# A change to a kernel

A Trainium2 kernel in Tile. Each change is traced through the code before it is run; then its result is given, and at the end why.

## The inputs

From the reference program:

~~~python
D_MODEL = 1024
BATCH = 1
SEQ = 512
DEPTH = 2
N_MIXERS = 2
N_DIFF_LAYERS = (DEPTH + 1) // 2
N_SWA_LAYERS = DEPTH // 2
DIFF_HEADS = 8
DIFF_HEAD_DIM = D_MODEL // DIFF_HEADS // 2
DIFF_Q_BLOCK = 128
SWA_Q_HEADS = 16
SWA_KV_HEADS = 4
SWA_GROUP = SWA_Q_HEADS // SWA_KV_HEADS
SWA_HEAD_DIM = D_MODEL // SWA_Q_HEADS
WINDOW = 128
SWA_BLOCK = WINDOW
ROPE_DIM = 64
ROPE_THETA = 10000.0
D_FF = 2816
CONV_WIDTH = 3
PLE_DIM = 256
EPS = 1e-6
DEPTH_2 = 1
CONV_CH = D_MODEL // 2
CONV_WIDTH_2 = 31
N_HEADS = 8
HEAD_DIM = 64
ATTN_WIDTH = N_HEADS * HEAD_DIM
D_FF_2 = ((8 * D_MODEL // 3 + 255) // 256) * 256
Q_BLOCK = 128
COL_SIZES = (2 * CONV_CH,
             ATTN_WIDTH,
             ATTN_WIDTH,
             ATTN_WIDTH,
             N_HEADS,
             D_MODEL,
             D_MODEL)
IN_COLS = sum(COL_SIZES)
COL_SPLITS = tuple(int(s) for s in np.cumsum(COL_SIZES)[:-1])
_drawn_inputs = setup_inputs
def setup_inputs(seed=0):
    out = dict(first_inputs(seed))
    for name, value in second_inputs(seed + 1).items():
        if name != "x":
            out[name + "_2"] = value
    return out
def setup_inputs(seed=0):
    import zlib
    import numpy as np
    out = dict(_drawn_inputs(seed))
    spreads = {}
    factors = {'ple_norm': 5.292,
     'swa_sinks': 8.0,
     'ffn_conv_b': 3.106,
     'g_mix_2': 5.589,
     'b_dw_2': 4.161,
     'g_conv_ln_2': 22.287,
     'b_conv_ln_2': 23.206,
     'g_q_2': 8.0,
     'g_k_2': 8.0,
     'g_ffn_2': 10.949}
    for name, (base, spread) in spreads.items():
        noise = np.random.default_rng([zlib.crc32(name.encode()), seed]).standard_normal(out[name].shape)
        drawn = base * np.exp(spread * noise) if base else spread * noise
        out[name] = __import__('jax').numpy.asarray(drawn.astype(out[name].dtype))
    for name, factor in factors.items():
        out[name] = (out[name] * factor).astype(out[name].dtype)
    return out
~~~

## The kernel

This version passes the check below. Parts that the changes do not touch are left out, as marked.

~~~python
import math
from collections import deque
from contextlib import ExitStack
from itertools import chain, cycle, islice
import numpy as np
import concourse.bass as bass
import concourse.tile as tile
from concourse import mybir
F32 = mybir.dt.float32
F32R = mybir.dt.float32r
I32 = mybir.dt.int32
AF = mybir.ActivationFunctionType
ALU = mybir.AluOpType
AX = mybir.AxisListType
PSUM = bass.MemoryType.PSUM
P = 128
D = 1024
T = 512
KD = D // P
DFF = 2816
NF = DFF // P
FCH = (11, 11)
ACC = 2
SC = 3
EPS = 1e-6
# ... lines 26 to 51 left out
def build(tc, nc, a, out, stop=99, dbg=None):
    c = Ctx()
    es = ExitStack()
    cp = es.enter_context(tc.tile_pool(name="cp", bufs=1))
    hp = es.enter_context(tc.tile_pool(name="hp", bufs=1))
    wp = es.enter_context(tc.tile_pool(name="wp", bufs=3))
    xp = es.enter_context(tc.tile_pool(name="xp", bufs=16))
    fp = es.enter_context(tc.tile_pool(name="fp", bufs=3))
    sm = es.enter_context(tc.tile_pool(name="sm", bufs=4))
    acc = es.enter_context(tc.tile_pool(name="acc", bufs=ACC, space=PSUM))
    att = es.enter_context(tc.tile_pool(name="att", bufs=2, space=PSUM))
    V, S, G, TE, Q = nc.vector, nc.scalar, nc.gpsimd, nc.tensor, nc.sync
    sp = cp.tile([P, _SPW], F32, name="sp")
    cn = cp.tile([P, 641], F32, name="cn")
    onesf = cp.tile([P, P], F32, name="onesf")
    onesr = cp.tile([P, P], F32R, name="onesr")
    epsc = cp.tile([P, 1], F32, name="epsc")
    Q.dma_start(out=sp, in_=a["sp"])
    Q.dma_start(out=cn, in_=a["cn"])
# ... lines 71 to 77 left out
    def spc(name, i=0, n=1):
        o, w = _SP[name]
        return sp[:, o + i : o + i + n]
    def rd(t):
        return t.bitcast(F32)
# ... lines 83 to 86 left out
    def act(**kw):
        name = SETS[kw["func"]]
        if aset["name"] != name:
            ld = S.preload_act_table_set(name)
            for u in aset["users"]:
                tc.add_manual_dep(ld.ins, u, nosync, reason="tables in order")
            aset.update(name=name, load=ld.ins.name, users=[])
        i = S.activation(**kw)
        tc.add_manual_dep(i.ins, aset["load"], nosync, reason="tables in order")
        aset["users"].append(i.ins.name)
    bg = deque()
    def bg_step(n=4):
        for _ in range(n):
            if bg:
                bg.popleft()()
    lo_eng = [V]
    def wunit(name, idx, n, c0=0):
        raw = wp.tile([P, n], F32, tag="wr", name="wr", bufs=2)
        Q.dma_start(out=raw, in_=a[name][idx][:, c0 : c0 + n])
        hi = wp.tile([P, n], F32R, tag="wh", name="wh")
        lo = wp.tile([P, n], F32R, tag="wl", name="wl")
        S.copy(out=hi, in_=raw)
        lo_eng[0].tensor_tensor(out=lo, in0=raw, in1=rd(hi), op=ALU.subtract)
        return hi, lo
    def split(hi, lo, src, scale=None):
        if scale is None:
            S.copy(out=hi, in_=src)
            V.tensor_tensor(out=lo, in0=src, in1=rd(hi), op=ALU.subtract)
        else:
            S.activation(out=hi, in_=src, func=AF.Copy, scale=scale)
            V.scalar_tensor_tensor(out=lo, in0=src, scalar=scale, in1=rd(hi), op0=ALU.mult, op1=ALU.subtract)
    def mm3(ps, L, R, start, stop):
        (lh, ll), (rh, rl) = L, R
        TE.matmul(ps, lh, rh, start=start, stop=False)
        TE.matmul(ps, lh, rl, start=False, stop=False)
        TE.matmul(ps, ll, rh, start=False, stop=stop)
    def rsqrt_small(v, n):
        y = sm.tile([P, n], F32, tag="rs_y", name="rs_y")
        V.tensor_scalar(out=y.bitcast(I32), in0=v.bitcast(I32), scalar1=-0.5, scalar2=1597463007.0, op0=ALU.mult, op1=ALU.add)
        for _ in range(3):
            t = sm.tile([P, n], F32, tag="rs_t", name="rs_t")
            V.tensor_tensor(out=t, in0=y, in1=y, op=ALU.mult)
            V.scalar_tensor_tensor(out=t, in0=t, scalar=-0.5, in1=v, op0=ALU.mult, op1=ALU.mult)
            y2 = sm.tile([P, n], F32, tag="rs_y", name="rs_y")
            V.scalar_tensor_tensor(out=y2, in0=t, scalar=1.5, in1=y, op0=ALU.add, op1=ALU.mult)
            y = y2
        return y
    def bcast_row(rt, dst):
        r2 = sm.tile([P, 2, 4], F32R, tag="r2", name="r2")
        V.tensor_copy(r2[:, 0], rt)
        V.tensor_tensor(out=r2[:, 1], in0=rt, in1=rd(r2[:, 0]), op=ALU.subtract)
        ps = att.tile([P, T], F32, tag="tp", name="ps_bc")
        for z in range(2):
            dg = fp.tile([P, 4, P], F32R, tag="C", name="dg")
            V.tensor_tensor(
                out=dg,
                in0=ident[:, None, :].to_broadcast([P, 4, P]),
                in1=rd(r2[:, z])[:, :, None].to_broadcast([P, 4, P]),
                op=ALU.mult,
            )
            TE.matmul(ps, onesr, dg.rearrange("p a b -> p (a b)"), start=z == 0, stop=z == 1)
        S.copy(out=dst, in_=ps)
    def token_mean(ss, dst, scale, eps=EPS):
        ps = att.tile([P, 4], F32, tag="tp", name="ps_tm")
        for t in range(4):
            TE.matmul(ps[:, t : t + 1], ss[:, t * P : (t + 1) * P], onesf[:, 0:1], start=True, stop=True)
        V.tensor_scalar(out=dst, in0=ps, scalar1=scale, scalar2=eps, op0=ALU.mult, op1=ALU.add)
# ... lines 154 to 158 left out
        Q.dma_start(out=h[k], in_=a["x"][:, k * T : (k + 1) * T])
    class Quads:
        def __init__(self):
            self.t = []
        def __getitem__(self, k):
            if k // 4 == len(self.t):
                self.t.append([xp.tile([P, 4, T], F32R, tag="X", name="xq", bufs=4) for _ in range(2)])
            return tuple(z[:, k % 4] for z in self.t[k // 4])
    def operand(kind):
        if kind == 1:
            return Quads()
        return [tuple(xp.tile([P, T], F32R, tag=t, name="x" + t, bufs=8) for t in ("O", "V")) for _ in range(KD)]
    class Norm:
# ... lines 172 to 174 left out
        def add(self, k):
# ... lines 176 to 178 left out
            sq = self.ss if k == 0 else fp.tile([P, T], F32, tag="C", name="sq")
# ... lines 180 to 185 left out
        def finish(self):
            v = sm.tile([P, 4], F32, tag="nv", name="nv")
            token_mean(self.ss, v, 1.0 / D)
            self.rt = rsqrt_small(v, 4)
            self.rb = sm.tile([P, T], F32, tag="rb", name="rb", bufs=2)
# ... lines 191 to 193 left out
    def wide(on):
        tags["next"] = cycle(("acc", "sc") if on else ("acc",))
    def bank(shape=(P, T)):
        t = next(tags["next"])
        return (acc if t == "acc" else att).tile(list(shape), F32, tag=t, name="ps_d", bufs=ACC if t == "acc" else SC)
    wide(True)
    def dense(name, idx, x, nk=KD):
        ps = bank()
        npc = -(-nk // KD)
        k0 = 0
        for pc in range(npc):
            n = (nk - k0 + npc - pc - 1) // (npc - pc)
            wh, wl = early.pop((name, idx), None) or wunit(name, idx, n * P, k0 * P)
            for j in range(n):
                k = k0 + j
                mm3(ps, (wh[:, j * P : (j + 1) * P], wl[:, j * P : (j + 1) * P]), x[k], k == 0, k == nk - 1)
            k0 += n
        bg_step()
        return ps
    def tok_major(name, idx, x):
        pss = [bank((P, 2, 256)) for _ in range(2)]
        ws = [wunit(name, idx + u, 1024) for u in range(2)]
        for t in range(4):
            for k in range(KD):
                xs = tuple(z[:, t * P : (t + 1) * P] for z in x[k])
                c0 = k % 4 * 256
                mm3(pss[t // 2][:, t % 2], xs, tuple(w[:, c0 : c0 + 256] for w in ws[k // 4]), k == 0, k == KD - 1)
        bg_step(8)
        return [pss[t // 2][:, t % 2] for t in range(4)]
    def evac_scaled(ps, rb, tag="A"):
        u = fp.tile([P, T], F32, tag=tag, name="u")
        V.tensor_tensor(out=u, in0=ps, in1=rb, op=ALU.mult)
        return u
# ... lines 227 to 234 left out
        pi = fp.tile([P, T], I32, tag="A", name="pi")
        Q.dma_start(out=pi, in_=a["positions"].partition_broadcast(P).rearrange("p a t -> p (a t)"))
        ang = fp.tile([P, T], F32, tag="A", name="ang")
        V.tensor_copy(ang, pi)
        V.tensor_scalar(out=ang, in0=ang, scalar1=invf, scalar2=None, op0=ALU.mult)
# ... lines 240 to 244 left out
            n = fp.tile([P, T], F32, tag="C", name="n")
# ... lines 246 to 248 left out
            r = fp.tile([P, T], F32, tag="B", name="r", bufs=4)
# ... lines 250 to 257 left out
        V.tensor_tensor(out=cs[0], in0=cosT, in1=rb, op=ALU.mult)
        V.tensor_tensor(out=cs[1], in0=sinT, in1=rb, op=ALU.mult)
# ... lines 260 to 262 left out
            t1 = fp.tile([P, T], F32, tag="A", name="t1")
            V.tensor_tensor(out=t1, in0=p0, in1=cs[0], op=ALU.mult)
            t2 = fp.tile([P, T], F32, tag="C", name="t2")
# ... lines 266 to 269 left out
    def rope_split(pool, psA, psB, scale=None, bufs=2):
        hl = pool.tile([P, 4, T], F32R, tag="rt", name="rt", bufs=bufs)
        for ab, t in enumerate(rope(psA, psB)):
            split(hl[:, ab], hl[:, 2 + ab], t, scale)
        return hl
    def q_stack(pool, tag, bufs, hl, j, s):
        st = pool.tile([P, T], F32R, tag=tag, name="qst", bufs=bufs)
        for b in range(2):
            Q.dma_start(out=rd(st[64 * b : 64 * b + 64]), in_=rd(hl[32 * j : 32 * j + 32, 2 * (b ^ s) : 2 * (b ^ s) + 2]))
        return st
    def k_stack(pool, tag, bufs, hl, j, s, kl):
        st = pool.tile([P, T], F32R, tag=tag, name="kst", bufs=bufs)
        for b in range(2):
            Q.dma_start(out=rd(st[64 * b : 64 * b + 64]), in_=rd(hl[32 * j : 32 * j + 32, 0:2]))
        Q.dma_start(out=rd(kl[64 * s : 64 * s + 64]), in_=rd(hl[32 * j : 32 * j + 32, 2:4]))
        return st
    def scores(ps, q, k, kl, s, qc, kc, stop=True):
# ... lines 287 to 292 stand in the diff
        ap = pes.enter_context(tc.tile_pool(name="ap0", bufs=2, reuse_waits="tile"))
        lam = sm.tile([P, 1], F32, tag="lam", name="lam", bufs=1)
        lt = sm.tile([P, 2, 64], F32, tag="lt", name="lt", bufs=1)
        lv = spc("lam", 0, 256).rearrange("p (a b d) -> p a b d", a=2, b=2)
        V.tensor_tensor(out=lt, in0=lv[:, :, 0], in1=lv[:, :, 1], op=ALU.mult)
        l2 = sm.tile([P, 2], F32, tag="l2", name="l2", bufs=1)
        V.tensor_reduce(out=l2, in_=lt, axis=AX.X, op=ALU.add)
# ... lines 300 to 306 stand in the diff
            kl = ap.tile([P, T], F32R, tag="kl", name="klo", bufs=2)
            return [k_stack(ap, "kh", 6, hl, j0 + s, s, kl) for s in range(2)], kl
        def vproj(pair):
            pss = tok_major("w_v0", pair * 2, x)
            vt = []
            for t in range(4):
                hl = xp.tile([P, 2, 256], F32R, tag="V", name="vt", bufs=8)
                split(hl[:, 0], hl[:, 1], pss[t], nm.rt[:, t : t + 1])
                vt.append(hl)
            return vt
        of = {}
        def head(hd, qs, ks, vt):
            po = att.tile([P, T], F32, tag="po", name="ps_o", bufs=1)
            at = None
            for i in range(4):
                nmx = sm.tile([P, 2], F32, tag="nmx", name="nmx")
                sums = sm.tile([P, 2], F32, tag="sums", name="sums")
                ee = []
                for s in range(2):
                    ps = att.tile([P, T], F32, tag="sc", name="ps_s", bufs=SC)
                    scores(ps, qs[s], ks[0][s], ks[1], s, slice(i * P, (i + 1) * P), slice(0, T))
                    V.tensor_reduce(out=nmx[:, s : s + 1], in_=ps, axis=AX.X, op=ALU.max, negate=True)
                    e = fp.tile([P, T], F32, tag="B", name="e", bufs=4)
# ... lines 330 to 334 left out
                S.activation(out=ee[1], in_=ee[1], func=AF.Copy, scale=rec[:, 1:2])
                V.scalar_tensor_tensor(out=ee[0], in0=ee[0], scalar=rec[:, 0:1], in1=ee[1], op0=ALU.mult, op1=ALU.subtract)
                pt = att.tile([P, 4, P], F32, tag="tp", name="ps_t")
                for kb in range(4):
                    TE.transpose(pt[:, kb], ee[0][:, kb * P : (kb + 1) * P], ident)
                if i % 2 == 0:
                    at = [ap.tile([P, 4, 256], F32R, tag="at", name="at", bufs=4) for _ in range(2)]
                qo = slice((i % 2) * P, (i % 2) * P + P)
                split(at[0][:, :, qo], at[1][:, :, qo], pt)
                if i % 2:
                    co = slice((hd % 2) * P, (hd % 2) * P + P)
                    for kb in range(4):
                        mm3(po[:, (i - 1) * P : (i + 1) * P], (vt[kb][:, 0, co], vt[kb][:, 1, co]), (at[0][:, kb], at[1][:, kb]), kb == 0, kb == 3)
                yield
            o = xp.tile([P, T], F32, tag="O", name="o", bufs=8)
            S.copy(out=o, in_=po)
# ... lines 351 to 374 stand in the diff
        def wo_part(k0, k1, m):
            ps = bank()
            wh, wl = wunit("w_o0", m, (k1 - k0) * P, k0 * P)
            for k in range(k0, k1):
                c0 = (k - k0) * P
                mm3(ps, (wh[:, c0 : c0 + P], wl[:, c0 : c0 + P]), ox[k], k == k0, k == k1 - 1)
            V.tensor_tensor(out=h[m], in0=h[m], in1=ps, op=ALU.add)
        pq, pk, vts, qs, ks = {}, {}, {}, {}, {}
        def proj(g, w):
            pa = dense("w_qk0", g * 4 + w * 2, x)
            yield
            pb = dense("w_qk0", g * 4 + w * 2 + 1, x)
            (pk if w else pq)[g] = rope_split(ap, pa, pb, None if w else 0.125)
            yield
        def stacks(g):
            for j in range(2):
# ... lines 391 to 411 left out
        fill = {hd: [] for hd in range(8)}
# ... lines 413 to 419 left out
        for hd in range(8):
            fl = chain(*fill[hd])
# ... lines 422 to 436 left out
        cs[:] = [cosT, sinT]
        for m in range(KD):
            wo_part(6, 8, m)
            nxt.add(m)
        nxt.finish()
    def swa(nm, nxt):
        x = nm.x
        pes = ExitStack()
        ap = pes.enter_context(tc.tile_pool(name="ap1", bufs=1, reuse_waits="tile"))
        hl = rope_split(ap, dense("w_qk1", 8, x), dense("w_qk1", 9, x), None, 1)
        kls = [ap.tile([P, T], F32R, tag="kl", name="klo", bufs=2) for _ in range(2)]
        ks = [k_stack(ap, "kh", 4, hl, j, j % 2, kls[j // 2]) for j in range(4)]
        ox = Quads()
        qs = {}
        def qproj(hk):
            pa = dense("w_qk1", 2 * hk, x)
# ... lines 453 to 459 stand in the diff
            vt = []
            for t in range(4):
                hl = [ap.tile([P, 256], F32R, tag="v", name="v1", bufs=8) for _ in range(2)]
                split(hl[0], hl[1], pss[t], nm.rt[:, t : t + 1])
                vt.append(hl)
            return vt
        def block(hk, n):
            lo_k, hi_k = max(n - 1, 0), min(n + 2, 4)
            w = (hi_k - lo_k) * P
            mo = (lo_k - (n - 1)) * P
            m4 = sm.tile([P, 4], F32, tag="m4", name="m4")
            s4 = sm.tile([P, 4], F32, tag="s4", name="s4")
            n4 = sm.tile([P, 4], F32, tag="n4", name="n4")
            e4 = sm.tile([P, 4], F32, tag="e4", name="e4")
            ee = []
            for g in range(4):
                ps = att.tile([P, 384], F32, tag="sc", name="ps_s", bufs=SC)
                scores(ps[:, :w], qs[hk][g], ks[hk], kls[hk // 2], hk % 2, slice(n * P, (n + 1) * P), slice(lo_k * P, hi_k * P))
                e = (ap if n % 2 else fp).tile([P, 384], F32, tag="e" if n % 2 else "B", name="e", bufs=4)
                V.tensor_tensor_reduce(
                    out=e[:, :w], in0=ps[:, :w], in1=mask[:, mo : mo + w], scale=1.0,
                    scalar=spc("sinks", 4 * hk + g), op0=ALU.add, op1=ALU.max, accum_out=m4[:, g : g + 1],
                )
                ee.append(e)
            V.tensor_scalar(out=n4, in0=m4, scalar1=-1.0, scalar2=None, op0=ALU.mult)
            V.tensor_tensor(out=e4, in0=spc("sinks", 4 * hk, 4), in1=m4, op=ALU.subtract)
            act(out=e4, in_=e4, func=AF.Exp)
            for g in range(4):
                act(out=ee[g][:, :w], in_=ee[g][:, :w], func=AF.Exp, bias=n4[:, g : g + 1], scale=1.0, accum_out=s4[:, g : g + 1])
            V.tensor_tensor(out=s4, in0=s4, in1=e4, op=ALU.add)
# ... lines 490 to 496 stand in the diff
                pt = att.tile([P, T], F32, tag="tp", name="ps_t")
                for g in range(4):
                    TE.transpose(pt[:, g * P : (g + 1) * P], ee[g][:, b * P : (b + 1) * P], ident)
                ah = tuple(ap.tile([P, T], F32R, tag="at", name="at", bufs=4) for _ in range(2))
                split(*ah, pt)
                at.append(ah)
            po = att.tile([64, T], F32, tag="po", name="ps_o", bufs=1)
            for b, ah in enumerate(at):
                vb = tuple(z[:, hk * 64 : hk * 64 + 64] for z in vt[lo_k + b])
                mm3(po, vb, ah, b == 0, b == len(at) - 1)
            par = slice((hk % 2) * 64, (hk % 2) * 64 + 64)
            ox[hk // 2 * 4]
            oh, ol = (z[par, :, n * P : (n + 1) * P] for z in ox.t[hk // 2])
            split(oh, ol, po.rearrange("p (g q) -> p g q", g=4))
            yield
        def wo_part(hf, m):
            ps = bank()
            wh, wl = wunit("w_o1", m, 4 * P, 4 * P * hf)
# ... lines 515 to 520 left out
        for _ in qproj(0):
            pass
        vt = vproj()
        wide(False)
        lo_eng[0] = G
        fill = chain(*(qproj(hk) for hk in range(1, 4)), *(wo_first(m) for m in range(KD)))
        steps = [block(hk, n) for hk in range(4) for n in range(4)]
        late = None
        for i, st in enumerate(steps):
# ... lines 530 to 532 left out
            late = st
# ... lines 534 to 536 left out
        for _ in fill:
# ... lines 538 to 545 left out
    def ffn(nm, up, down, nxt, conv=None, final=None):
        pes = ExitStack()
        gp = pes.enter_context(tc.tile_pool(name="gp", bufs=2, reuse_waits="tile"))
# ... lines 549 to 553 left out
            t = fp.tile([P, T], F32, tag="B", name="t", bufs=4)
# ... lines 555 to 559 left out
        for ch, nf in enumerate(FCH):
            gx = []
            for f in range(f0, f0 + nf):
# ... lines 563 to 566 left out
                hi = gp.tile([P, T], F32R, tag="g", name="gh", bufs=2 * max(FCH))
                lo = gp.tile([P, T], F32R, tag="g", name="gl", bufs=2 * max(FCH))
# ... lines 569 to 582 left out
    def ple(l, nm, nxt):
        pes = ExitStack()
        pp = pes.enter_context(tc.tile_pool(name="pp", bufs=1, reuse_waits="tile"))
        pr = pp.tile([P, 2, T], F32, name="pr")
        Q.dma_start(out=pr.rearrange("p a t -> p (a t)"), in_=a["p"][l])
# ... lines 588 to 591 left out
        for u in range(2):
            raw = pp.tile([P, 2, T], F32, name=f"ppw{u}")
            Q.dma_start(out=raw.rearrange("p a t -> p (a t)"), in_=a["w_pp"][2 * l + u])
            wh = pp.tile([P, 2, T], F32R, name=f"ppwh{u}")
            wl = pp.tile([P, 2, T], F32R, name=f"ppwl{u}")
            split(wh, wl, raw)
            wpr.append((wh, wl))
        for m in range(KD):
            ps = dense(f"w_pg{l}", m, nm.x)
            wh, wl = wpr[m // 4]
# ... lines 602 to 614 left out
    class MixNorm:
# ... lines 616 to 620 left out
        def add(self, k):
# ... lines 622 to 624 left out
            for ss, g in zip(self.ss, (1.0, spc("fin", k))):
                if k == 0:
                    S.activation(out=ss, in_=h[k], func=AF.Square, scale=g)
                else:
                    sq = fp.tile([P, T], F32, tag="C", name="sq")
                    S.activation(out=sq, in_=h[k], func=AF.Square, scale=g)
                    G.tensor_tensor(out=ss, in0=ss, in1=sq, op=ALU.add)
        def finish(self):
            v = sm.tile([P, 4], F32, tag="nv", name="nv")
# ... lines 634 to 637 left out
            v2 = sm.tile([P, 4], F32, tag="nv", name="nv")
            token_mean(self.ss[1], v2, 1.0 / D, 0.0)
            V.tensor_tensor(out=v2, in0=v2, in1=rf, op=ALU.mult)
            V.tensor_tensor(out=v2, in0=v2, in1=rf, op=ALU.mult)
            V.tensor_scalar(out=v2, in0=v2, scalar1=EPS, scalar2=None, op0=ALU.add)
            r2 = rsqrt_small(v2, 4)
            self.rt = sm.tile([P, 4], F32, tag="rx", name="rx", bufs=1)
            V.tensor_tensor(out=self.rt, in0=r2, in1=rf, op=ALU.mult)
            self.rb = sm.tile([P, T], F32, tag="rb", name="rb", bufs=2)
            bcast_row(self.rt, self.rb)
            rbf = sm.tile([P, T], F32, tag="rb", name="rbf", bufs=2)
            bcast_row(rf, rbf)
            for k in range(KD):
                V.scalar_tensor_tensor(out=h[k], in0=h[k], scalar=spc("fin", k), in1=rbf, op0=ALU.mult, op1=ALU.mult)
    def mix(nm, nxt):
# ... lines 653 to 670 stand in the diff
            pa = dense("w_a", 2 * m, x)
            pb = dense("w_a", 2 * m + 1, x)
            ua = evac_scaled(pa, nm.rb)
            ub = evac_scaled(pb, nm.rb)
            act(out=ub, in_=ub, func=AF.Sigmoid)
            pad = mp.tile([P, NT - 1 + T], F32, tag="cv", name="pad", bufs=8)
            G.memset(pad[:, 0 : NT - 1], 0.0)
            V.tensor_tensor(out=pad[:, NT - 1 :], in0=ua, in1=ub, op=ALU.mult)
            pads.append(pad)
        for m in range(4):
            accs.append(mp.tile([P, T], F32, tag="cv", name="cacc", bufs=8))
        def tap(m, j):
            src = pads[m][:, j : j + T]
            w = spc("dw", m * NT + j)
            if j == 0:
                V.tensor_scalar(out=accs[m], in0=src, scalar1=w, scalar2=spc("bdw", m), op0=ALU.mult, op1=ALU.add)
            elif m < 2:
                V.scalar_tensor_tensor(out=accs[m], in0=src, scalar=w, in1=accs[m], op0=ALU.mult, op1=ALU.add)
            else:
                t = fp.tile([P, T], F32, tag="C", name="tap")
                S.activation(out=t, in_=src, func=AF.Copy, scale=w)
# ... lines 692 to 773 stand in the diff
            TE.matmul(pc, sel, cl, start=False, stop=True)
            nb = fp.tile([P, T], F32, tag="A", name="nb")
            S.copy(out=nb, in_=pc)
            ee = []
# ... lines 778 to 786 stand in the diff
                e = fp.tile([P, T], F32, tag="B", name="e", bufs=4)
                V.tensor_tensor_reduce(
                    out=e[:, :wd], in0=ps[:, :wd], in1=nb[:, :wd], scale=1.0, scalar=-3.0e38,
                    op0=ALU.add, op1=ALU.max, accum_out=mx,
                )
                V.tensor_scalar(out=mx, in0=mx, scalar1=-1.0, scalar2=None, op0=ALU.mult)
                act(out=e[:, :wd], in_=e[:, :wd], func=AF.Exp, bias=mx, scale=1.0, accum_out=su)
# ... lines 794 to 882 stand in the diff
            Q.dma_start(out=out[m * P : (m + 1) * P, :], in_=h[m])
    n0 = Norm(lambda k: spc("an0", k), 1, True)
    for k in range(KD):
        load_x(k)
        if k == 3:
            early["w_qk0", 2] = wunit("w_qk0", 2, 1024)
        n0.add(k)
    rope_tables()
    n0.finish()
    rope_scaled(n0.rb)
    f0 = Norm(lambda k: spc("fn0", k), 2)
    diff_attention(n0, f0)
    if stop == 1:
        dump()
        rp_es.close()
# ... lines 898 to 946 left out
def pack(i):
# ... lines 948 to 966 left out
        for ch, nf in enumerate(FCH):
# ... lines 968 to 981 left out
    for ch, nf in enumerate(FCH):
# ... lines 983 to 985 left out
    def put(name, v):
        o, n = _SP[name]
        sp[: v.shape[0], o : o + n] = v
    for l in range(2):
        put(f"an{l}", _fm(i["attn_norm"][l]))
        put(f"fn{l}", _fm(i["ffn_norm"][l]))
        put(f"pn{l}", _fm(i["ple_norm"][l]))
        cw = i["ffn_conv_w"][l].reshape(3, 2, NF, P).transpose(3, 2, 1, 0)
        put(f"cw{l}", cw.reshape(P, -1))
        put(f"cb{l}", i["ffn_conv_b"][l].reshape(2, NF, P).transpose(2, 1, 0).reshape(P, -1))
    put("fin", _fm(i["final_norm"]))
    put("gmix", _fm(i["g_mix_2"][0]))
    put("gffn", _fm(i["g_ffn_2"][0]))
    put("lam", np.broadcast_to(i["diff_lambda"][0].reshape(1, 256), (P, 256)))
    put("subln", i["diff_subln"][0][:, None])
    put("sinks", np.broadcast_to(i["swa_sinks"][0][None], (P, 16)))
    put("dw", i["w_dw_2"][0].reshape(31, 4, P).transpose(2, 1, 0).reshape(P, -1))
    put("bdw", _fm(i["b_dw_2"][0]))
    put("lng", _fm(i["g_conv_ln_2"][0]))
# ... lines 1005 to 1011 stand in the diff
    qi, ki = np.arange(P)[:, None], np.arange(P)[None]
    cn[:, 128:256] = np.where(ki >= qi, 0.0, NEG)
    cn[:, 384:512] = np.where(ki <= qi, 0.0, NEG)
    cn[:, 512:640] = np.where(ki <= qi, 0.0, NEG)
    invf = (10000.0 ** (-np.arange(0, 64, 2, dtype=np.float64) / 64)).astype(np.float32)
    cn[:, 640] = np.tile(invf, 4)
    r["cn"] = cn
    return {k: np.ascontiguousarray(v) for k, v in r.items()}
def kernel(**inputs):
    import concourse.bacc as bacc
    from concourse.bass_utils import run_bass_kernel_spmd
    arrays = pack({k: np.asarray(v) for k, v in inputs.items()})
    nc = bacc.Bacc("TRN2", target_bir_lowering=False, num_devices=1)
    aps = {}
    for name, v in arrays.items():
# ... lines 1027 to 1032 left out
~~~

## The check

Each version is built for the chip and then run in the instruction-level simulator with its race detector on. The run must end, and the outputs must be finite and agree with the reference within bounds. A version can fail by a data race, a semaphore race, a deadlock, NaN or inf, wrong values, a read of memory that it has not written, or a refusal by the build. The simulator fills memory that was never written with NaN and refuses most reads of bytes that still belong to an earlier tile. Tile gives a tile its slot at its first write; tiles of one tag take their slots in the order in which the code first writes them, while other ready work may be reordered; a deadlock over slots is found when the kernel is built.

## Change 1, to the kernel above

~~~diff
--- before.py
+++ after.py
@@ -287,6 +287,29 @@
         hi = slice(64 * s, 64 * s + 64)
         TE.matmul(ps, q[:, qc], k[:, kc], start=True, stop=False)
         TE.matmul(ps, q[hi, qc], kl[hi, kc], start=False, stop=stop)
+    def inv_rms_factor(n):
+        return -32.0 / n
+    epsn = {}
+    for n in (64, P):
+        epsn[n] = cp.tile([P, 1], F32, name=f"eps{n}")
+        V.memset(epsn[n], n * EPS)
+    def inv_rms(u, sel, n):
+        sq = fp.tile([P, T], F32, tag="C", name="isq")
+        S.activation(out=sq, in_=u, func=AF.Square)
+        sh = fp.tile([P, T], F32R, tag="A", name="ish")
+        sl = fp.tile([P, T], F32R, tag="C", name="isl")
+        S.copy(out=sh, in_=sq)
+        G.tensor_tensor(out=sl, in0=sq, in1=rd(sh), op=ALU.subtract)
+        ps = att.tile([P, T], F32, tag="sc", name="ps_ss", bufs=SC)
+        TE.matmul(ps, sel, sh, start=True, stop=False)
+        TE.matmul(ps, sel, sl, start=False, stop=True)
+        y = fp.tile([P, T], F32, tag="C", name="iy")
+        act(out=y, in_=ps, func=AF.Ln, scale=1.0 / n, bias=epsc)
+        act(out=y, in_=y, func=AF.Exp, scale=-0.5)
+        S.activation(out=sq, in_=y, func=AF.Square, scale=0.125)
+        V.scalar_tensor_tensor(out=sq, in0=ps, scalar=epsn[n], in1=sq, op0=ALU.add, op1=ALU.mult)
+        V.scalar_tensor_tensor(out=y, in0=sq, scalar=-3.0 * n / 64, in1=y, op0=ALU.add, op1=ALU.mult)
+        return y, inv_rms_factor(n)
     def diff_attention(nm, nxt):
         x = nm.x
         pes = ExitStack()
@@ -300,7 +323,7 @@
         act(out=l2, in_=l2, func=AF.Exp)
         V.tensor_scalar(out=lam, in0=l2[:, 0:1], scalar1=l2[:, 1:2], scalar2=0.8 - 0.6 * math.exp(0.0), op0=ALU.subtract, op1=ALU.add)
         g8 = sm.tile([P, 1], F32, tag="g8", name="g8", bufs=1)
-        V.tensor_scalar(out=g8, in0=spc("subln"), scalar1=1.0 - (0.8 - 0.6 * math.exp(0.0)), scalar2=None, op0=ALU.mult)
+        V.tensor_scalar(out=g8, in0=spc("subln"), scalar1=1.0 - (0.8 - 0.6 * math.exp(0.0)), scalar2=inv_rms_factor(P), op0=ALU.mult, op1=ALU.mult)
         def q_stacks(hl, j0):
             return [q_stack(hp, "H", KD, hl, j0 + s, s) for s in range(2)]
         def k_stacks(hl, j0):
@@ -351,24 +374,8 @@
             of[hd] = o
         def head_norm(hd):
             o = of[hd]
-            sq = fp.tile([P, T], F32, tag="A", name="osq")
-            S.activation(out=sq, in_=o, func=AF.Square)
-            sh = ap.tile([P, T], F32R, tag="sqh", name="sqh", bufs=1)
-            sl_ = fp.tile([P, T], F32R, tag="C", name="sql")
-            S.copy(out=sh, in_=sq)
-            G.tensor_tensor(out=sl_, in0=sq, in1=rd(sh), op=ALU.subtract)
-            pv = att.tile([P, T], F32, tag="sc", name="ps_ss", bufs=SC)
-            TE.matmul(pv, onesr, sh, start=True, stop=False)
-            TE.matmul(pv, onesr, sl_, start=False, stop=True)
-            v = fp.tile([P, T], F32, tag="A", name="ov")
-            V.tensor_scalar(out=v, in0=pv, scalar1=1.0 / P, scalar2=EPS, op0=ALU.mult, op1=ALU.add)
-            y = fp.tile([P, T], F32, tag="C", name="oy")
-            act(out=y, in_=v, func=AF.Ln)
-            act(out=y, in_=y, func=AF.Exp, scale=-0.5)
-            S.activation(out=sq, in_=y, func=AF.Square)
-            V.scalar_tensor_tensor(out=sq, in0=sq, scalar=-0.5, in1=v, op0=ALU.mult, op1=ALU.mult)
-            V.scalar_tensor_tensor(out=y, in0=sq, scalar=1.5, in1=y, op0=ALU.add, op1=ALU.mult)
-            G.tensor_tensor(out=o, in0=o, in1=y, op=ALU.mult)
+            w, _ = inv_rms(o, onesr, P)
+            G.tensor_tensor(out=o, in0=o, in1=w, op=ALU.mult)
         ox = Quads()
         def o_split(hd):
             split(*ox[hd], of[hd], g8)
@@ -453,7 +460,7 @@
             yield
             hl = rope_split(ap, pa, dense("w_qk1", 2 * hk + 1, x), 0.125, 1)
             yield
-            qs[hk] = [q_stack(ap, "qs", 7, hl, j, hk % 2) for j in range(4)]
+            qs[hk] = [q_stack(ap, "qs", 6, hl, j, hk % 2) for j in range(4)]
             yield
         def vproj():
             pss = tok_major("w_v1", 0, x)
@@ -490,7 +497,7 @@
             r4 = sm.tile([P, 4], F32, tag="r4", name="r4")
             V.reciprocal(out=r4, in_=s4)
             for g in range(4):
-                G.tensor_scalar(out=ee[g][:, :w], in0=ee[g][:, :w], scalar1=r4[:, g : g + 1], scalar2=None, op0=ALU.mult)
+                V.tensor_scalar(out=ee[g][:, :w], in0=ee[g][:, :w], scalar1=r4[:, g : g + 1], scalar2=None, op0=ALU.mult)
             yield
             at = []
             for b in range(hi_k - lo_k):
@@ -653,18 +660,21 @@
         x = nm.x
         pes = ExitStack()
         mp = pes.enter_context(tc.tile_pool(name="mp", bufs=1, reuse_waits="tile"))
-        trir = mp.tile([P, P], F32R, name="trir")
-        idr = mp.tile([P, P], F32R, name="idr")
-        nid = mp.tile([8, 8], F32R, name="nid")
-        blkr = mp.tile([P, P], F32R, name="blkr")
+        aes = ExitStack()
+        ma = aes.enter_context(tc.tile_pool(name="ma", bufs=1, reuse_waits="tile"))
+        trir = ma.tile([P, P], F32R, name="trir")
+        idr = ma.tile([P, P], F32R, name="idr")
+        nid = ma.tile([8, 8], F32R, name="nid")
+        blkr = ma.tile([P, P], F32R, name="blkr")
         V.tensor_copy(trir, tri)
         V.tensor_copy(idr, ident)
         V.tensor_scalar(out=nid, in0=ident[0:8, 0:8], scalar1=-1.0, scalar2=None, op0=ALU.mult)
         V.memset(blkr.bitcast(I32), 0)
         V.tensor_copy(blkr[0:64, 0:64], onesf[0:64, 0:64])
         V.tensor_copy(blkr[64:128, 64:128], onesf[64:128, 64:128])
-        gq = sm.tile([P, 1], F32, tag="gq", name="gq", bufs=1)
-        V.tensor_scalar(out=gq, in0=spc("gq"), scalar1=0.125, scalar2=None, op0=ALU.mult)
+        gqk = sm.tile([P, 2], F32, tag="gqk", name="gqk", bufs=1)
+        V.tensor_scalar(out=gqk[:, 0:1], in0=spc("gq"), scalar1=0.125, scalar2=None, op0=ALU.mult)
+        V.tensor_copy(gqk[:, 1:2], spc("gk"))
         NT = 31
         pads, accs = [], []
         for m in range(4):
@@ -692,82 +702,65 @@
                 G.tensor_tensor(out=accs[m], in0=accs[m], in1=t, op=ALU.add)
         for m0 in range(2):
             for j in range(NT):
-                bg.append(lambda m=m0, j=j: tap(m, j))
-                bg.append(lambda m=m0 + 2, j=j: tap(m, j))
-        vq = Quads()
-        vt = [vq[t] for t in range(4)]
-        for hf in range(2):
-            pss = tok_major("w_v2", 2 * hf, x)
-            cols = slice(256 * hf, 256 * hf + 256)
-            for t in range(4):
-                split(vt[t][0][:, cols], vt[t][1][:, cols], pss[t], nm.rt[:, t : t + 1])
+                bg.append(lambda m=m0, j=j: (tap(m, j), tap(m + 2, j)))
         psf = bank((8, T))
         wh, wl = wunit("w_f", 0, 64)
         for k in range(KD):
             mm3(psf, (wh[:, k * 8 : k * 8 + 8], wl[:, k * 8 : k * 8 + 8]), x[k], k == 0, k == KD - 1)
         lg = fp.tile([8, T], F32, tag="A", name="lg")
         V.tensor_tensor(out=lg, in0=psf, in1=nm.rb[0:8, :], op=ALU.mult)
-        V.tensor_scalar(out=lg, in0=lg, scalar1=spc("bf")[0:8, :], scalar2=None, op0=ALU.add)
-        y = fp.tile([8, T], F32, tag="B", name="fy", bufs=4)
-        V.scalar_tensor_tensor(out=y, in0=lg, scalar=-1.0, in1=lg, op0=ALU.mult, op1=ALU.min)
+        fq, y, z, w = (sm.tile([P, 32], F32, tag="f" + n, name="f" + n, bufs=1) for n in "qyzw")
+        Q.dma_start(out=fq, in_=lg.rearrange("h (c t) -> h c t", t=32))
+        V.tensor_scalar(out=fq, in0=fq, scalar1=spc("bf"), scalar2=None, op0=ALU.add)
+        V.scalar_tensor_tensor(out=y, in0=fq, scalar=-1.0, in1=fq, op0=ALU.mult, op1=ALU.min)
         act(out=y, in_=y, func=AF.Exp)
-        z = fp.tile([8, T], F32, tag="B", name="fz", bufs=4)
         V.tensor_scalar(out=z, in0=y, scalar1=2.0, scalar2=None, op0=ALU.add)
         V.reciprocal(out=z, in_=z)
         V.tensor_tensor(out=z, in0=z, in1=y, op=ALU.mult)
-        w = fp.tile([8, T], F32, tag="B", name="fw", bufs=4)
         V.tensor_tensor(out=w, in0=z, in1=z, op=ALU.mult)
         V.tensor_scalar(out=y, in0=w, scalar1=2.0 / 17.0, scalar2=2.0 / 15.0, op0=ALU.mult, op1=ALU.add)
         for n in (13, 11, 9, 7, 5, 3, 1):
             V.tensor_tensor(out=y, in0=y, in1=w, op=ALU.mult)
             V.tensor_scalar(out=y, in0=y, scalar1=2.0 / n, scalar2=None, op0=ALU.add)
         V.tensor_tensor(out=y, in0=y, in1=z, op=ALU.mult)
-        V.scalar_tensor_tensor(out=y, in0=lg, scalar=0.0, in1=y, op0=ALU.min, op1=ALU.subtract)
+        V.scalar_tensor_tensor(out=y, in0=fq, scalar=0.0, in1=y, op0=ALU.min, op1=ALU.subtract)
+        lf = fp.tile([8, T], F32, tag="A", name="lf")
+        Q.dma_start(out=lf.rearrange("h (c t) -> h c t", t=32), in_=y)
         cc = fp.tile([8, T], F32, tag="A", name="cc")
-        V.tensor_tensor_scan(out=cc, data0=y, data1=y, initial=0.0, op0=ALU.add, op1=ALU.bypass)
-        ch = mp.tile([8, T], F32R, name="ch")
-        cl = mp.tile([8, T], F32R, name="cl")
+        V.tensor_tensor_scan(out=cc, data0=lf, data1=lf, initial=0.0, op0=ALU.add, op1=ALU.bypass)
+        ch = ma.tile([8, T], F32R, name="ch")
+        cl = ma.tile([8, T], F32R, name="cl")
         split(ch, cl, cc)
-        def unit_heads(ps, g):
+        def unit_heads(ps, g, tag, bufs):
             u = evac_scaled(ps, nm.rb)
-            sq = fp.tile([P, T], F32, tag="C", name="qsq")
-            S.activation(out=sq, in_=u, func=AF.Square)
-            qs = mp.tile([P, 2, T], F32R, tag="rt", name="qsh", bufs=2)
-            S.copy(out=qs[:, 0], in_=sq)
-            G.tensor_tensor(out=qs[:, 1], in0=sq, in1=rd(qs[:, 0]), op=ALU.subtract)
-            pv = att.tile([P, T], F32, tag="sc", name="ps_ss", bufs=SC)
-            TE.matmul(pv, blkr, qs[:, 0], start=True, stop=False)
-            TE.matmul(pv, blkr, qs[:, 1], start=False, stop=True)
-            v = fp.tile([P, T], F32, tag="A", name="qv")
-            V.tensor_scalar(out=v, in0=pv, scalar1=1.0 / 64, scalar2=EPS, op0=ALU.mult, op1=ALU.add)
-            y = fp.tile([P, T], F32, tag="C", name="qy")
-            act(out=y, in_=v, func=AF.Ln)
-            act(out=y, in_=y, func=AF.Exp, scale=-0.5)
-            S.activation(out=sq, in_=y, func=AF.Square)
-            V.scalar_tensor_tensor(out=sq, in0=sq, scalar=-0.5, in1=v, op0=ALU.mult, op1=ALU.mult)
-            V.scalar_tensor_tensor(out=y, in0=sq, scalar=1.5, in1=y, op0=ALU.add, op1=ALU.mult)
-            V.tensor_tensor(out=u, in0=u, in1=y, op=ALU.mult)
-            hl = mp.tile([P, 2, T], F32R, tag="rt", name="qhl", bufs=2)
-            split(hl[:, 0], hl[:, 1], u, g)
+            w, f = inv_rms(u, blkr, 64)
+            G.tensor_tensor(out=u, in0=u, in1=w, op=ALU.mult)
+            gs = sm.tile([P, 1], F32, tag="gs", name="gs")
+            V.tensor_scalar(out=gs, in0=g, scalar1=f, scalar2=None, op0=ALU.mult)
+            hl = ma.tile([P, 2, T], F32R, tag=tag, name="qhl", bufs=bufs)
+            split(hl[:, 0], hl[:, 1], u, gs)
             return hl
+        sts = {}
         def qk(m):
-            hq = unit_heads(dense("w_qk2", 2 * m, x), gq)
-            hk = unit_heads(dense("w_qk2", 2 * m + 1, x), spc("gk"))
-            st = []
+            pk = dense("w_qk2", 2 * m + 1, x)
+            hk = unit_heads(pk, gqk[:, 1:2], "hk", 2)
+            yield
+            pq = dense("w_qk2", 2 * m, x)
+            hq = unit_heads(pq, gqk[:, 0:1], "hq", 1)
+            yield
             for j in range(2):
                 sl = slice(64 * j, 64 * j + 64)
-                tl = [mp.tile([P, T], F32R, tag="st", name="st", bufs=10) for _ in range(3)]
+                q, k = (ma.tile([P, T], F32R, tag="st", name="st", bufs=7) for _ in range(2))
                 for b in range(2):
                     o = slice(64 * b, 64 * b + 64)
-                    Q.dma_start(out=rd(tl[0][o]), in_=rd(hq[sl, b]))
-                    Q.dma_start(out=rd(tl[1][o]), in_=rd(hk[sl, 0]))
-                    Q.dma_start(out=rd(tl[2][o]), in_=rd(hk[sl, 1]))
-                st.append(tl)
-            return st
+                    Q.dma_start(out=rd(k[o]), in_=rd(hk[sl, 0]))
+                    Q.dma_start(out=rd(q[o]), in_=rd(hq[sl, b ^ j]))
+                sts[2 * m + j] = q, k, hk[:, 1]
+            yield
         ox = Quads()
         OFF = (0, 512, 896, 1152)
-        def head(hd, st):
-            q, kh, kl = st
+        def head(hd):
+            q, kh, kl = sts[hd]
             pc = att.tile([P, T], F32, tag="tp", name="ps_c")
             sel = nid[:, hd : hd + 1].to_broadcast([8, P])
             TE.matmul(pc, sel, ch, start=True, stop=False)
@@ -778,9 +771,7 @@
             for i in range(4):
                 wd = (i + 1) * P
                 ps = att.tile([P, T], F32, tag="sc", name="ps_s", bufs=SC)
-                qi = q[:, i * P : (i + 1) * P]
-                TE.matmul(ps[:, :wd], qi, kh[:, :wd], start=True, stop=False)
-                TE.matmul(ps[:, :wd], qi, kl[:, :wd], start=False, stop=False)
+                scores(ps[:, :wd], q, kh, kl, hd % 2, slice(i * P, wd), slice(0, wd), False)
                 TE.matmul(ps[:, i * P : wd], idr, trir, start=False, stop=True)
                 mx = sm.tile([P, 1], F32, tag="mx", name="mx")
                 su = sm.tile([P, 1], F32, tag="su", name="su")
@@ -794,89 +785,126 @@
                 V.reciprocal(out=su, in_=su)
                 V.tensor_scalar(out=e[:, :wd], in0=e[:, :wd], scalar1=su, scalar2=None, op0=ALU.mult)
                 ee.append(e)
-            ah = mp.tile([P, 1280], F32R, tag="ah", name="ah", bufs=1)
-            al = mp.tile([P, 1280], F32R, tag="al", name="al", bufs=1)
+                yield
+            ah, al = (ma.tile([P, 1280], F32R, tag=n, name=n, bufs=1) for n in ("ah", "al"))
             for kb in range(4):
                 wd = T - kb * P
                 pt = att.tile([P, T], F32, tag="tp", name="ps_t")
                 for i in range(kb, 4):
                     TE.transpose(pt[:, (i - kb) * P : (i - kb + 1) * P], ee[i][:, kb * P : (kb + 1) * P], ident)
                 split(ah[:, OFF[kb] : OFF[kb] + wd], al[:, OFF[kb] : OFF[kb] + wd], pt[:, :wd])
-            po = att.tile([64, T], F32, tag="tp", name="ps_o")
+            po = att.tile([64, T], F32, tag="po", name="ps_o", bufs=1)
             for kb in range(4):
                 wd = T - kb * P
                 vb = tuple(z[:, hd * 64 : hd * 64 + 64] for z in vt[kb])
                 mm3(po[:, kb * P :], vb, (ah[:, OFF[kb] : OFF[kb] + wd], al[:, OFF[kb] : OFF[kb] + wd]), kb == 0, kb == 3)
             par = slice((hd % 2) * 64, (hd % 2) * 64 + 64)
             split(*(z[par] for z in ox[hd // 2]), po)
-        sts = [qk(0)]
-        for m in range(4):
-            if m < 3:
-                sts.append(qk(m + 1))
-            for j in range(2):
-                head(2 * m + j, sts[m][j])
-                bg_step()
-        while bg:
-            bg.popleft()()
+            yield
+        vq = Quads()
+        vt = [vq[t] for t in range(4)]
+        def vproj(hf):
+            pss = tok_major("w_v2", 2 * hf, x)
+            cols = slice(256 * hf, 256 * hf + 256)
+            for t in range(4):
+                split(vt[t][0][:, cols], vt[t][1][:, cols], pss[t], nm.rt[:, t : t + 1])
+            yield
+        for _ in chain(qk(0), vproj(0)):
+            bg_step(2)
+        wide(False)
+        fill = {hd: [] for hd in range(8)}
+        for m in (1, 2, 3):
+            g = qk(m)
+            fill[2 * m - 2].append(islice(g, 2))
+            fill[2 * m - 1].append(g)
+        fill[1].append(vproj(1))
+        late = None
+        for hd in range(8):
+            g = head(hd)
+            fl = chain(*fill[hd])
+            for i in range(4):
+                next(g)
+                bg_step(1)
+                if late is not None and i == 0:
+                    next(late)
+                next(fl, None)
+            late = g
+        next(late)
+        wide(True)
+        aes.close()
+        ges = ExitStack()
+        gp = ges.enter_context(tc.tile_pool(name="mg", bufs=1, reuse_waits="tile"))
+        def gate(j, m):
+            t = evac_scaled(dense("w_g", 2 * m + j, x), nm.rb)
+            act(out=t, in_=t, func=AF.Tanh, scale=0.5)
+            return t
+        def gated(out, j, m, src):
+            t = gate(j, m)
+            wh, wl = wunit("w_ca", m, 4 * P, 4 * P * j)
+            ps = bank()
+            for k in range(4):
+                mm3(ps, (wh[:, k * P : (k + 1) * P], wl[:, k * P : (k + 1) * P]), src[k], k == 0, k == 3)
+            V.scalar_tensor_tensor(out=t if out is None else out, in0=t, scalar=1.0, in1=ps, op0=ALU.add, op1=ALU.mult)
+            return t
         def chan_sum(tiles):
             s = fp.tile([P, T], F32, tag="A", name="cs")
             G.tensor_tensor(out=s, in0=tiles[0], in1=tiles[1], op=ALU.add)
             G.tensor_tensor(out=s, in0=s, in1=tiles[2], op=ALU.add)
             G.tensor_tensor(out=s, in0=s, in1=tiles[3], op=ALU.add)
-            ps = att.tile([P, T], F32, tag="sc", name="ps_cs", bufs=SC)
-            TE.matmul(ps, onesf, s, start=True, stop=True)
-            return ps
-        ps = chan_sum(accs)
-        sqs = []
-        for m in range(4):
-            V.scalar_tensor_tensor(out=accs[m], in0=ps, scalar=-1.0 / 512, in1=accs[m], op0=ALU.mult, op1=ALU.add)
-            sq = fp.tile([P, T], F32, tag="B", name="csq", bufs=4)
-            S.activation(out=sq, in_=accs[m], func=AF.Square)
-            sqs.append(sq)
-        ps = chan_sum(sqs)
-        v = fp.tile([P, T], F32, tag="A", name="cvv")
-        V.tensor_scalar(out=v, in0=ps, scalar1=1.0 / 512, scalar2=EPS, op0=ALU.mult, op1=ALU.add)
-        y = fp.tile([P, T], F32, tag="C", name="cvy")
-        t = fp.tile([P, T], F32, tag="C", name="cvt")
-        act(out=y, in_=v, func=AF.Ln)
-        act(out=y, in_=y, func=AF.Exp, scale=-0.5)
-        V.tensor_tensor(out=t, in0=y, in1=y, op=ALU.mult)
-        V.scalar_tensor_tensor(out=t, in0=t, scalar=-0.5, in1=v, op0=ALU.mult, op1=ALU.mult)
-        V.scalar_tensor_tensor(out=y, in0=t, scalar=1.5, in1=y, op0=ALU.add, op1=ALU.mult)
-        cx = [mp.tile([P, T], F32R, tag="cv", name="cxh", bufs=8) for _ in range(4)]
-        for m in range(4):
-            V.tensor_tensor(out=accs[m], in0=accs[m], in1=y, op=ALU.mult)
-            t = fp.tile([P, T], F32, tag="B", name="csi", bufs=4)
-            act(out=t, in_=accs[m], func=AF.Silu, scale=spc("lng", m), bias=spc("lnb", m))
-            lo = mp.tile([P, T], F32R, tag="cv", name="cxl", bufs=8)
-            split(cx[m], lo, t)
-            cx[m] = (cx[m], lo)
+            return s
+        def conv_norm():
+            s = chan_sum(accs)
+            sh, sl = (fp.tile([P, T], F32R, tag="C", name="csh") for _ in range(2))
+            split(sh, sl, s)
+            ps = att.tile([P, T], F32, tag="tp", name="ps_cs")
+            TE.matmul(ps, onesr, sh, start=True, stop=False)
+            TE.matmul(ps, onesr, sl, start=False, stop=True)
+            sqs = []
+            for m in range(4):
+                V.scalar_tensor_tensor(out=accs[m], in0=ps, scalar=-1.0 / 512, in1=accs[m], op0=ALU.mult, op1=ALU.add)
+                sq = fp.tile([P, T], F32, tag="B", name="csq", bufs=4)
+                S.activation(out=sq, in_=accs[m], func=AF.Square)
+                sqs.append(sq)
+            yield
+            s = chan_sum(sqs)
+            v = sm.tile([P, 4], F32, tag="nv", name="nv")
+            token_mean(s, v, 1.0 / 512)
+            rb = fp.tile([P, T], F32, tag="B", name="crb", bufs=4)
+            bcast_row(rsqrt_small(v, 4), rb)
+            yield
+            cx = [mp.tile([P, T], F32R, tag="cv", name="cxh", bufs=8) for _ in range(4)]
+            for m in range(4):
+                G.tensor_tensor(out=accs[m], in0=accs[m], in1=rb, op=ALU.mult)
+                t = fp.tile([P, T], F32, tag="B", name="csi", bufs=4)
+                act(out=t, in_=accs[m], func=AF.Silu, scale=spc("lng", m), bias=spc("lnb", m))
+                lo = mp.tile([P, T], F32R, tag="cv", name="cxl", bufs=8)
+                split(cx[m], lo, t)
+                cx[m] = (cx[m], lo)
+            yield cx
+        cn_ = conv_norm()
+        tb, cx = [], None
+        for m in range(KD):
+            t = gp.tile([P, T], F32, tag="tb", name="tb", bufs=8)
+            gated(t, 1, m, ox)
+            tb.append(t)
+            if m < 3:
+                while bg:
+                    bg.popleft()()
+            else:
+                cx = next(cn_, None) or cx
+        mq = Quads()
         mx = []
         for m in range(KD):
-            gt = []
-            for j in range(2):
-                t = evac_scaled(dense("w_g", 2 * m + j, x), nm.rb)
-                act(out=t, in_=t, func=AF.Tanh, scale=0.5)
-                gt.append(t)
-            wh, wl = wunit("w_ca", m, 1024)
-            for j, src in enumerate((cx, ox)):
-                ps = att.tile([P, T], F32, tag="sc", name="ps_y", bufs=SC)
-                for k in range(4):
-                    w0 = (4 * j + k) * P
-                    mm3(ps, (wh[:, w0 : w0 + P], wl[:, w0 : w0 + P]), src[k], k == 0, k == 3)
-                V.scalar_tensor_tensor(out=gt[j], in0=gt[j], scalar=1.0, in1=ps, op0=ALU.add, op1=ALU.mult)
-            G.tensor_tensor(out=gt[0], in0=gt[0], in1=gt[1], op=ALU.add)
-            if m % 4 == 0:
-                mq = xp.tile([P, 4, T], F32R, tag="X", name="mh", bufs=4)
-            hi = mq[:, m % 4]
-            lo = mp.tile([P, T], F32R, tag="st", name="ml", bufs=10)
-            split(hi, lo, gt[0], 0.5)
-            mx.append((hi, lo))
+            t = gated(None, 0, m, cx)
+            G.tensor_tensor(out=t, in0=t, in1=tb[m], op=ALU.add)
+            mx.append(mq[m] if m < 4 else tuple(gp.tile([P, T], F32R, tag="mg", name="mg", bufs=8) for _ in range(2)))
+            split(*mx[m], t, 0.5)
         for m in range(KD):
             ps = dense("w_out2", m, mx)
             V.tensor_tensor(out=h[m], in0=h[m], in1=ps, op=ALU.add)
             nxt.add(m)
         nxt.finish()
+        ges.close()
         pes.close()
     def dump():
         for m in range(KD):
@@ -1005,7 +1033,7 @@
     put("lnb", _fm(i["b_conv_ln_2"][0]))
     put("gq", np.tile(i["g_q_2"][0], 2)[:, None])
     put("gk", np.tile(i["g_k_2"][0], 2)[:, None])
-    put("bf", i["b_forget_2"][0][:, None])
+    put("bf", np.repeat(i["b_forget_2"][0], 16)[:, None])
     r["sp"] = sp
     cn = np.zeros((P, _CNW), np.float32)
     cn[:, 0:128] = np.eye(P)
~~~

### Trace

1. Hunks in order.
- Hunk 1 adds `inv_rms_factor`, `epsn` (two `[P, 1]` tiles in `cp`) and `inv_rms`, which uses `fp` tags C (3 tiles) and A (1) and PSUM tag `sc`.
- Hunk 2 puts a factor into `g8`.
- Hunk 3 makes `head_norm` call `inv_rms`; `ap0` loses tag `sqh`.
- Hunk 4 takes `qs` from 7 slots to 6.
- Hunk 5 moves a scaling from G to V.
- Hunk 6 splits `mp` into `mp` and `ma`, and adds `gqk`.
- Hunk 7 pairs the taps, moves the forget gate to `[128, 32]` through two DMAs, and rewrites `unit_heads` and `qk` (`hk` 2, `hq` 1, `st` 7).
- Hunk 8 uses `scores` in `head`.
- Hunk 9 makes `head` a generator with `late`, adds pool `mg`, `gated` and `conv_norm`, and puts `po` on tag `po`.
- Hunk 10 repeats `bf` 16 times.

2. Algebra of `inv_rms`. Let v = ps/n + EPS and y ≈ v^-0.5. `func=AF.Square, scale=0.125` gives y²/64. The next line gives (ps + n·EPS)·y²/64 = n·v·y²/64. Adding `-3.0 * n / 64` and multiplying by y gives (n/64)·y·(v·y² − 3) = −(n/32)·y·(1.5 − 0.5·v·y²). The factor −32/n undoes this exactly. For n = 128 it is −0.25 and goes into `g8`; for n = 64 it is −0.5 and goes into `gs`. The fill of `epsc` is left out, but it feeds only the starting guess, which the Newton step corrects with `epsn`.

3. Operands of `inv_rms`. The first `scalar_tensor_tensor` has `ps` in PSUM, `sq` in SBUF and a `[P, 1]` pointer. The Trainium skill's PSUM page allows at most one PSUM tensor input on VectorE, which holds. G reads only `sq` and `sh`, both in SBUF. `epsn` is written by `V.memset` before any use. Its two tiles carry different names in a one-slot pool, so is the tag taken from the name? Passing code keeps `ppwh0` and `ppwh1` alive together in `pp` with bufs=1, under one variable, so names do separate tags.

4. Slots of `inv_rms`. C holds `sq`, `sl`, `y`: three of three. No other C tile is written between the first and the last use, since `dense`, and so the taps, runs before the call. A holds `u` and `sh` in `mix`, plus a live `nb`: three of three. The next head's `nb` comes after both are released by lines already emitted. No cycle.

5. `qs` at 6. Four tiles of `qs[hk]` are live when `qs[hk+1]` is stacked, so the third new one waits for `qs[hk][0]` and the fourth for `qs[hk][1]`. Their last readers are g = 0 and g = 1 of `block(hk, 3)`, in one loop without a yield. With 7 slots the fourth already waited on g = 0 of that block. The readers need older `qs`, `ks`, `kls` and an `sc` bank, none of which waits on the new stack. Closed.

6. Forget gate. `fq[128, 32]` takes `lg` seen as `[8, 16, 32]`: partition 16h + c gets lg[h, 32c + t]. Bias 16h + c is `np.repeat(.., 16)`, so it is head h's. The return DMA inverts the map into `lf`, all 8 rows by 512. Partitions sit on dim 0 on both sides, as the SBUF and DMA pages require; later dims stay inside a row of 512. The element-count-matched shapes resemble `q_stack`'s `[64, T]` from `[32, 2, T]`. Then y = min(x, 0) − log1p(exp(−|x|)), with `fq` unchanged until the last line reads it. The scan reads `lf`.

7. Stacks and `scores`. For j = 0, q rows 0–63 are hq part 0 and rows 64–127 part 1; for j = 1 `b ^ j` swaps them. Both halves of k are hk part 0. The first matmul gives (q_hi + q_lo)·k_hi. The second takes `q[hi]` with hi = 64j, which is part 0 in either case, against `kl[hi]` = hk[64j.., 1], the same head's low part. Stop is False and the `idr`/`trir` matmul ends the group, as wanted.

8. The generators. `qk(m)` yields after hk, after hq and after the stacks. `islice(g, 2)` in head 2m−2 takes the first two; head 2m−1 takes the stacks. So `sts[2m]` exists before `head(2m)` starts: m = 1 in heads 0 and 1, m = 3 in heads 4 and 5. `vproj(1)` runs in head 1; its columns 256–511 are first read for head 4. Each head yields four times in its loop and once at the end; `next(late)` runs the tail, and head 7's tail follows the loop.

9. `st` at 7: at the stacks of m, head 2m−2 has emitted all its scores, head 2m−1 holds 2 tiles, and 4 are new: 6 of 7. `hk` at 2: hk(m−2) has been fully read by head 2m−3. `hq` at 1: its stacks precede the next write.

10. Suspicion: B has 4 slots, all holding the old head's `ee`, when the new head's `e` for i = 0 is emitted before the tail that transposes the old ones. Is this a deadlock? The new `tensor_tensor_reduce` waits for old `ee[0]`, released by the tail's kb = 0 transpose. That transpose needs a `tp` bank (two; `pc` frees its own through `nb`), then `ah`/`al`, `po` and `ox`, and never a B tile or an `act` table. Other ready work may pass the waiting instruction, so the tail proceeds. The new `ps` holds only one of three `sc` banks. Closed.

11. PSUM banks: acc 2, tp 2, sc 3, po 1, eight in all. `wide(False)` keeps `dense` off `sc` during the heads, and `tok_major` takes the two acc banks.

12. Convolution. 62 paired entries stay in `bg`; all are drained at m = 0 of the `tb` loop at the latest, before `conv_norm` starts at m = 3. It yields None, None, then `cx` at m = 5; `or cx` keeps it for m = 6 and 7. `cv`: first writes run cx0, lo0, cx1, lo1 into the four dead pads, then cx2 and lo2 into accs[0] and accs[1], already read by their Silu. `token_mean` and `bcast_row` yield the token-wise inverse root as in `Norm`. B: `crb` plus three rotating `csi`.

13. Gates. j = 1 pairs `w_g` 2m+1, columns 512.. of `w_ca` and `ox`; j = 0 pairs 2m, columns 0.. and `cx`: the same pairing as the removed lines. X tiles: vq 2, ox 2, then mq 2 after vq's last read in head 7's tail. `tb` needs 8 and `mg` 8 (m = 4..7, two each).

14. Space and scopes. `ma` closes before `mg` opens and both lie inside `mp`, so the stack order holds. Per partition, mix had about 61.9 KB in `mp`; `mp` + `ma` is now about 59.9 KB, and `mg` (32 KB) is below `ma` (42.5 KB). `sm` and `cp` grow by about 0.7 KB for every phase; `ap0` and `ap1` each give back 2 KB. The total of the feed-forward phase cannot be formed from the printed lines.

15. Weighing. No line produces a wrong number, an unwritten read or a cycle. The riskiest new access is the new head's `e` over the old `ee` slots, closed by the independence of the tail from B (step 10). What remains is the unseen space of the feed-forward phase and the builder's view of the two gate DMAs. The forecast is that the version passes.

Verdict before the run: it passes the check (chance of passing: 85 in 100).

### Result

The version passed the check.

## Why change 1 passed

A near version deadlocked:

~~~text
DeadlockException: Deadlock detected!
Tile ish_13106 (needed by I-13108, InstTensorCopy from kernel.py::301) is waiting for a slot of tag 'A' of pool 'fp' (bufs=3); all of that tag's slots are held by nb_13018, u_12968, u_13102.
Tile qhl_12988 (needed by I-12989, InstActivation from kernel.py::116) is waiting for a slot of tag 'hk' of pool 'ma' (bufs=2); all of that tag's slots are held by qhl_12302, qhl_12744.
Tile wh_13732 (needed by I-13734, InstTensorCopy from kernel.py::108) is waiting for a slot of tag 'wh' (without tag= or offset=, a tile's tag is its name) of pool 'wp' (bufs=3); all of that tag's slots are held by wh_13622, wh_13677, wh_13699.
[cut]
~~~

From that version to this one:

~~~diff
--- before.py
+++ after.py
@@ -813,8 +813,14 @@
             bg_step(2)
         wide(False)
-        fill = chain(qk(1), vproj(1), qk(2), qk(3))
+        fill = {hd: [] for hd in range(8)}
+        for m in (1, 2, 3):
+            g = qk(m)
+            fill[2 * m - 2].append(islice(g, 2))
+            fill[2 * m - 1].append(g)
+        fill[1].append(vproj(1))
         late = None
         for hd in range(8):
             g = head(hd)
+            fl = chain(*fill[hd])
             for i in range(4):
                 next(g)
@@ -822,6 +828,5 @@
                 if late is not None and i == 0:
                     next(late)
-                if i < 2 or hd == 1:
-                    next(fill, None)
+                next(fl, None)
             late = g
         next(late)
~~~

The tightest place is tag `hk` with two slots. `hk[:, 1]` of qk(m) is read by both heads 2m and 2m+1, so qk(m) is safe when it claims a slot only after head 2m−3 has emitted its last `scores` (an earlier claim need not deadlock: the near version called hk(2) in head 1 at i = 2, before that head's last scores, and the ring closed only at hk(3)). `fill[2 * m - 2].append(islice(g, 2))` ensures that: hk(3) is written in head 4, after heads 2 and 3.

The near version's `if i < 2 or hd == 1` spends two trips in head 0, four in head 1, and two in head 2, so qk(3)'s key half is called in head 2 at i = 1. Both slots then hold hk(1) and hk(2), likely qhl_12302 and qhl_12744, and qhl_12988 needs head 3's last scores. In head 3 at i = 0 the query half follows. Its ish_13106 finds tag A held by nb_13018 (likely head 3's), u_12968 (key half, waiting for its `qhl`) and u_13102. `ps_ss` needs that `ish`, and it precedes head 3's remaining `ps_s` in tag `sc`. Those scores would free both hk(1) and `nb`, so the ring closes. The deciding rule is first writes in code order per tag, stated with the check; the message gives the holders. The `sc` link is read from the code, as the message is cut.

On a chip. No chip run of this version is shown, and a pass in the simulator leaves that open.

The trace in hindsight. The forecast was right. Step 9 decided it with "hk(m−2) has been fully read by head 2m−3", resting on step 8's schedule; step 4's "No cycle" needs this, since `u` is released only once its `qhl` has a slot, a link step 4 leaves unspoken. Step 15 ranks the B slots as riskiest; the near run failed at `hk` and A instead. Recounted: 62 pairs, 6 of 7 `st`, eight banks, about 61.9 KB before and about 59.9 KB after in mix all hold. Open doubts settled: the feed-forward space in step 14 fits, the builder takes both gate DMAs, and step 3's name-as-tag reading is confirmed by the message's own words. Step 2 left `epsc`'s fill unseen.

To carry over. When generators interleave a producer with its consumers over a small tag, check for each new first write that the last reader of the slot it takes is already emitted, and follow what the waiting tile holds through the other tags, PSUM included.
